# A change to a kernel

A Trainium2 kernel in Tile. Each change is traced through the code before it is run; then its result is given, and at the end why.

## The inputs

From the reference program:

~~~python
D_MODEL = 2048
BATCH = 1
SEQ = 256
DEPTH = 2
W_CONV = D_MODEL // 2
HEAD_DIM = 64
N_Q_HEADS = (D_MODEL // 2) // HEAD_DIM
N_KV_HEADS = N_Q_HEADS // 4
GQA_GROUP = N_Q_HEADS // N_KV_HEADS
W_ATT = N_Q_HEADS * HEAD_DIM
W_KV = N_KV_HEADS * HEAD_DIM
W_MIX = W_CONV + W_ATT
IN_SPLITS = [W_CONV, W_CONV, W_CONV, W_ATT, W_KV, W_KV, W_ATT]
W_IN = sum(IN_SPLITS)
CONV_WIDTH = 31
CONV_PAD = CONV_WIDTH // 2
WINDOW = 128
BLK = 128
NUM_BUCKETS = 32
MAX_DISTANCE = 128
PLE_DIM = 256
EPS = 1e-6
NEG = -1e30
N_MIXERS = 2
BLOCK = 128
NEG_INF = -1e30
RMS_EPS = 1e-6
FOX_HEAD_DIM = 64
FOX_HEADS = D_MODEL // FOX_HEAD_DIM
FOX_WIDTH = FOX_HEADS * FOX_HEAD_DIM
FOX_IN = 4 * FOX_WIDTH + FOX_HEADS
SWA_HEAD_DIM = 64
SWA_Q_HEADS = D_MODEL // SWA_HEAD_DIM
SWA_KV_HEADS = SWA_Q_HEADS // 8
SWA_GROUP = SWA_Q_HEADS // SWA_KV_HEADS
SWA_WINDOW = 128
SWA_WIDTH = SWA_Q_HEADS * SWA_HEAD_DIM
SWA_KV_WIDTH = SWA_KV_HEADS * SWA_HEAD_DIM
ROPE_THETA = 500000.0
def setup_inputs(seed=0):
    out = dict(first_inputs(seed))
    for name, value in second_inputs(seed + 1).items():
        if name != "x":
            out[name + "_2"] = value
    return out
def setup_inputs(seed=0):
    import zlib
    import numpy as np
    out = dict(_drawn_inputs(seed))
    spreads = {}
    factors = {'norm_g': 5.873,
     'conv_b': 4.519,
     'cln_g': 7.49,
     'cln_b': 8.0,
     'sink': 8.0,
     'pe_g': 4.456,
     'norm_g_2': 6.484,
     'swa_sinks_2': 35.066,
     'final_g_2': 7.501}
    for name, (base, spread) in spreads.items():
        noise = np.random.default_rng([zlib.crc32(name.encode()), seed]).standard_normal(out[name].shape)
        drawn = base * np.exp(spread * noise) if base else spread * noise
        out[name] = __import__('jax').numpy.asarray(drawn.astype(out[name].dtype))
    for name, factor in factors.items():
        out[name] = (out[name] * factor).astype(out[name].dtype)
    return out
~~~

## The kernel

This version passes the check below.

~~~python
from contextlib import ExitStack
import numpy as np
import concourse.bass as bass
import concourse.tile as tile
from concourse import mybir
from concourse._compat import with_exitstack
from concourse.masks import make_identity
F32 = mybir.dt.float32
F32R = mybir.dt.float32r
AF = mybir.ActivationFunctionType
ALU = mybir.AluOpType
PSUM = bass.MemoryType.PSUM
DRAM = bass.MemoryType.DRAM
P = 128
T = 256
D = 2048
KC = D // P
NP = KC // 2
EPS = 1e-6
NEG = -1e30
TAPS = 31
PAD = TAPS // 2
AW = T + 2 * PAD
ROPE_HALF = 8
ROPE_THETA = 500000.0
CONV_PER_TICK = 4
WAIT_P, WAIT_V = 4, 2
@with_exitstack
def block_kernel(ctx: ExitStack, tc: tile.TileContext, I, out):
    nc = tc.nc
    V, A, G, PE = nc.vector, nc.scalar, nc.gpsimd, nc.tensor
    def pool(name, bufs, **kw):
        return ctx.enter_context(tc.tile_pool(name=name, bufs=bufs, **kw))
    cp = pool("const", 1)
    hp = pool("state", 1)
    opp = pool("operand", 1)
    wp = pool("weights", 1)
    ap_ = pool("attn", 1)
    sp = pool("small", 2)
    pp = pool("psum", 1, space=PSUM)
    dp = pool("dram", 1, space=DRAM)
    def work(name, shape=(P, 2, T)):
        return ap_.tile(list(shape), F32, tag=name, bufs=3 if name == "t" else 2, name=name)
    def mm_bank():
        return pp.tile([P, 2, T], F32, tag="mm", bufs=2, name="mm")
    def s_bank():
        return pp.tile([P, 2, T], F32, tag="s", bufs=2, name="s")
    def pt_bank():
        return pp.tile([P, 2, T], F32, tag="pt", bufs=2, name="pt")
    def o_bank():
        return pp.tile([P, 2, T], F32, tag="o", bufs=1, name="o")
    def cv_bank():
        return pp.tile([P, 2, T], F32, tag="cv", bufs=1, name="cv")
    def op_pair():
        hi = opp.tile([P, 2, T], F32R, tag="oh", bufs=12, name="oh")
        lo = opp.tile([P, 2, T], F32R, tag="ol", bufs=12, name="ol")
        return hi, lo
    background = []
    def start(gen, delay=0):
        background.append([delay, gen])
    def tick():
        for item in list(background):
            item[0] -= 1
            while item[0] <= 0:
                try:
                    item[0] = next(item[1])
                except StopIteration:
                    background.remove(item)
                    break
    def drain(gens=None):
        while any(gens is None or item[1] in gens for item in background):
            tick()
    h = [hp.tile([P, 2, T], F32, tag=f"h{j}", name=f"h{j}") for j in range(NP)]
    vec = cp.tile([P, 8, KC], F32, name="vec")
    cvec = cp.tile([P, 3, 2, 8], F32, name="cvec")
    sinkb = cp.tile([P, 2, 16], F32, name="sinkb")
    ssinkb = cp.tile([P, 32], F32, name="ssinkb")
    nsinkb = cp.tile([P, 2, 16], F32, name="nsinkb")
    nssinkb = cp.tile([P, 32], F32, name="nssinkb")
    bf = cp.tile([32, 1], F32, name="bf")
    mask = cp.tile([P, T], F32, name="mask")
    rbx = cp.tile([33, 16], F32, name="rbx")
    selr = cp.tile([P, 32], F32, name="selr")
    sel = cp.tile([P, 32], F32R, name="sel")
    ident = cp.tile([P, P], F32, name="ident")
    ones = cp.tile([P, 2], F32, name="ones")
    onesq = cp.tile([P, P], F32, name="onesq")
    cwh = cp.tile([P, 2, 8, TAPS], F32, name="cwh")
    chalf = cp.tile([P, 3, 2, 8], F32, name="chalf")
    peh = cp.tile([P, 2, KC], F32, name="peh")
    fgn = cp.tile([P, KC], F32, name="fgn")
    bd = dp.tile([16, 512], F32, name="bd")
    bdr = dp.tile([16, P, 512], F32, name="bdr")
    def load_h(js):
        for j in js:
            nc.sync.dma_start(out=h[j], in_=I["x"][:, 2 * j:2 * j + 2, :])
    def load_consts():
        nc.sync.dma_start(out=cvec, in_=I["cvec"])
        cw = work("t", (P, 2, 8, TAPS))
        nc.sync.dma_start(out=cw, in_=I["convw"])
        V.tensor_scalar(out=cwh, in0=cw, scalar1=0.5, scalar2=None, op0=ALU.mult)
        V.tensor_scalar(out=chalf, in0=cvec, scalar1=0.5, scalar2=None, op0=ALU.mult)
    def load_more_consts():
        onehot = work("t", (33, 512))
        nc.sync.dma_start(out=onehot, in_=I["onehot"])
        nc.sync.dma_start(out=rbx[0:32, :], in_=I["rel_bias"])
        nc.sync.dma_start(out=sinkb, in_=I["sink"][None, :, :].broadcast_to([P, 2, 16]))
        nc.sync.dma_start(out=ssinkb, in_=I["swa_sinks_2"][0:1, :].broadcast_to([P, 32]))
        nc.sync.dma_start(out=bf, in_=I["bf"])
        nc.sync.dma_start(out=mask, in_=I["cmask"])
        nc.sync.dma_start(out=selr, in_=I["sel"])
        V.tensor_scalar(out=nsinkb, in0=sinkb, scalar1=-1.0, scalar2=None, op0=ALU.mult)
        V.tensor_scalar(out=nssinkb, in0=ssinkb, scalar1=-1.0, scalar2=None, op0=ALU.mult)
        V.tensor_scalar(out=peh, in0=vec[:, 2:4, :], scalar1=0.5, scalar2=None, op0=ALU.mult)
        V.tensor_tensor(out=fgn, in0=vec[:, 4, :], in1=vec[:, 5, :], op=ALU.mult)
        V.tensor_copy(out=sel, in_=selr)
        yield 2
        ps = o_bank()
        PE.matmul(out=ps[0:16].rearrange("p a t -> p (a t)"), lhsT=rbx, rhs=onehot,
                  start=True, stop=True)
        brow = work("t", (16, 512))
        V.tensor_copy(out=brow, in_=ps[0:16].rearrange("p a t -> p (a t)"))
        nc.sync.dma_start(out=bd, in_=brow)
        for g in range(4):
            yield 2
            nc.sync.dma_start(out=bdr[4 * g:4 * g + 4].rearrange("h p t -> p h t"),
                              in_=bd[None, 4 * g:4 * g + 4, :].broadcast_to([P, 4, 512]))
    def load_bias(g2):
        b = ap_.tile([P, 2, 3 * P], F32, tag="bias", bufs=2, name="bias")
        base = bdr[2 * g2:2 * g2 + 2]
        src = bass.AP(tensor=base.tensor, offset=base.offset + 127,
                      ap=[[511, P], [512 * P, 2], [1, 3 * P]])
        nc.sync.dma_start(out=b, in_=src)
        return b
    count = [0]
    early = {}
    def load_unit(src):
        raw = wp.tile([P, 1024], F32, tag="wraw", bufs=4, name="wraw")
        nc.sync.dma_start(out=raw, in_=src)
        return raw
    def unit(src, pool_every, key=None):
        raw = early.pop(key) if key in early else load_unit(src)
        hi = wp.tile([P, 1024], F32R, tag="whi", bufs=3, name="whi")
        lo = wp.tile([P, 1024], F32R, tag="wlo", bufs=3, name="wlo")
        A.copy(out=hi, in_=raw)
        count[0] += 1
        eng = G if pool_every and count[0] % pool_every == 0 else V
        eng.tensor_tensor(out=lo, in0=raw, in1=hi.bitcast(F32), op=ALU.subtract)
        return hi, lo
    def gemm_half(ps, w, chunk, a, kh, op, pool_every, first, last):
        hi, lo = unit(w[chunk, kh], pool_every, key=(w.tensor.name, w.offset, chunk, kh))
        for k in range(8):
            c = kh * 8 + k
            xh, xl = op[c // 2][0][:, c % 2, :], op[c // 2][1][:, c % 2, :]
            PE.matmul(out=ps[:, a, :], lhsT=hi[:, k * P:(k + 1) * P], rhs=xh,
                      start=(first and k == 0), stop=False)
            PE.matmul(out=ps[:, a, :], lhsT=hi[:, k * P:(k + 1) * P], rhs=xl,
                      start=False, stop=False)
        for k in range(8):
            c = kh * 8 + k
            xh = op[c // 2][0][:, c % 2, :]
            PE.matmul(out=ps[:, a, :], lhsT=lo[:, k * P:(k + 1) * P], rhs=xh,
                      start=False, stop=(last and k == 7))
        tick()
    def gemm_pair(w, pair, op, pool_every, khs=(0, 1)):
        ps = mm_bank()
        for a in range(2):
            for n, kh in enumerate(khs):
                gemm_half(ps, w, 2 * pair + a, a, kh, op, pool_every, n == 0, n == 1)
        return ps
    def gemm_two_pairs(w, pairs, op, pool_every, khs=(0, 1), before_second=None):
        ps = [mm_bank(), mm_bank()]
        order = [(0, 0, 0), (1, 0, 0), (0, 0, 1), (0, 1, 0), (0, 1, 1), (1, 0, 1), (1, 1, 0),
                 (1, 1, 1)]
        for i, (b, a, n) in enumerate(order):
            if n == 1 and before_second is not None:
                before_second()
                before_second = None
            gemm_half(ps[b], w, 2 * pairs[b] + a, a, khs[n], op, pool_every, n == 0, n == 1)
            if i == 4:
                yield ps[0]
        yield ps[1]
    def gemm_all(w, op, pool_every, khs=(0, 1), before_second=None):
        yield from gemm_two_pairs(w, (0, 1), op, pool_every, khs, before_second)
        for j in range(2, NP):
            yield gemm_pair(w, j, op, pool_every, khs)
    def gemm_tok(w, op, pool_every, second):
        pss = [mm_bank()[:, 0, :], second()[:, 0, :]]
        for u in range(4):
            hi, lo = unit(w[u], pool_every)
            for k in range(4):
                c = 4 * u + k
                for t in range(2):
                    xh = op[c // 2][0][:, c % 2, t * P:(t + 1) * P]
                    xl = op[c // 2][1][:, c % 2, t * P:(t + 1) * P]
                    wh, wl = hi[:, k * T:(k + 1) * T], lo[:, k * T:(k + 1) * T]
                    PE.matmul(out=pss[t], lhsT=xh, rhs=wh, start=(c == 0), stop=False)
                    PE.matmul(out=pss[t], lhsT=xl, rhs=wh, start=False, stop=False)
                    PE.matmul(out=pss[t], lhsT=xh, rhs=wl, start=False, stop=(c == KC - 1))
            tick()
        return pss
    def bc2(t):
        return t[:, None, :].broadcast_to([P, 2, T])
    def times_R(ps, R):
        z = work("z")
        V.tensor_tensor(out=z, in0=ps, in1=bc2(R), op=ALU.mult)
        return z
    def split_into(hi, lo, src, scale=None):
        if scale is None:
            A.copy(out=hi, in_=src)
            V.tensor_tensor(out=lo, in0=src, in1=hi.bitcast(F32), op=ALU.subtract)
        else:
            A.activation(out=hi, in_=src, func=AF.Copy, scale=scale)
            V.scalar_tensor_tensor(out=lo, in0=src, scalar=scale, in1=hi.bitcast(F32),
                                   op0=ALU.mult, op1=ALU.subtract)
    def split(src, scale=None):
        hi, lo = op_pair()
        split_into(hi, lo, src, scale)
        return hi, lo
    def scaled_split(src, gcols, on_dve=False):
        hi, lo = op_pair()
        for a in range(2):
            g = gcols[:, a:a + 1]
            if on_dve:
                V.tensor_scalar(out=hi[:, a, :], in0=src[:, a, :], scalar1=g, scalar2=None,
                                op0=ALU.mult)
            else:
                A.activation(out=hi[:, a, :], in_=src[:, a, :], func=AF.Copy, scale=g)
            V.scalar_tensor_tensor(out=lo[:, a, :], in0=src[:, a, :], scalar=g,
                                   in1=hi[:, a, :].bitcast(F32), op0=ALU.mult,
                                   op1=ALU.subtract)
        return hi, lo
    class SumSq:
        def __init__(self, tag="acc"):
            self.tag, self.acc = tag, None
        def add(self, src, gcols=None):
            first = self.acc is None
            if first:
                self.acc = ap_.tile([P, 2, T], F32, tag=self.tag, bufs=1, name="acc")
                sq = self.acc
            else:
                sq = work("t")
            if gcols is None:
                A.activation(out=sq, in_=src, func=AF.Square)
            else:
                for a in range(2):
                    A.activation(out=sq[:, a, :], in_=src[:, a, :], func=AF.Square,
                                 scale=gcols[:, a:a + 1])
            if not first:
                V.tensor_tensor(out=self.acc, in0=self.acc, in1=sq, op=ALU.add)
        def fold(self):
            V.tensor_tensor(out=self.acc[:, 0, :], in0=self.acc[:, 0, :], in1=self.acc[:, 1, :],
                            op=ALU.add)
        def add_chunk(self, src):
            sq = work("t", (P, T))
            A.activation(out=sq, in_=src, func=AF.Square)
            V.tensor_tensor(out=self.acc[:, 0, :], in0=self.acc[:, 0, :], in1=sq, op=ALU.add)
        def token_sums(self):
            ps = o_bank()
            for t in range(2):
                PE.matmul(out=ps[:, 0, 2 * t:2 * t + 2], lhsT=self.acc[:, 0, t * P:(t + 1) * P],
                          rhs=ones, start=True, stop=True)
            return ps[:, 0, 0:4:2]
    def rsqrt_small(v, n):
        y = sp.tile([P, n], F32, tag="rs_y", bufs=4, name="rs_y")
        iv, iy = v.bitcast(mybir.dt.int32), y.bitcast(mybir.dt.int32)
        V.tensor_scalar(out=iy, in0=iv, scalar1=1, scalar2=None, op0=ALU.arith_shift_right)
        V.tensor_scalar(out=iy, in0=iy, scalar1=-1, scalar2=0x5F3759DF, op0=ALU.mult, op1=ALU.add)
        for _ in range(3):
            t1 = sp.tile([P, n], F32, tag="rs_t", bufs=4, name="rs_t")
            V.tensor_tensor(out=t1, in0=y, in1=y, op=ALU.mult)
            V.scalar_tensor_tensor(out=t1, in0=t1, scalar=-0.5, in1=v, op0=ALU.mult, op1=ALU.mult)
            y2 = sp.tile([P, n], F32, tag="rs_y", bufs=4, name="rs_y")
            V.scalar_tensor_tensor(out=y2, in0=t1, scalar=1.5, in1=y, op0=ALU.add, op1=ALU.mult)
            y = y2
        return y
    def mean_eps(ps, n, extra=None):
        v = sp.tile([P, 2], F32, tag="rs_v", bufs=2, name="rs_v")
        if extra is not None:
            u = sp.tile([P, 2], F32, tag="rs_u", bufs=2, name="rs_u")
            V.tensor_tensor(out=u, in0=ps, in1=extra, op=ALU.mult)
            ps = u
        V.tensor_scalar(out=v, in0=ps, scalar1=1.0 / n, scalar2=EPS, op0=ALU.mult, op1=ALU.add)
        return v
    def to_rows(col, R):
        ps = o_bank()
        for t in range(2):
            PE.transpose(out=ps[:, 0, t * P:(t + 1) * P],
                         in_=col[:, t:t + 1].broadcast_to([P, P]), identity=ident)
        A.copy(out=R, in_=ps[:, 0, :])
    def row_tile(name):
        return ap_.tile([P, T], F32, tag="R", bufs=4, name=name)
    def norm_gen(ss, n, box, wait=(1, 2)):
        ss.fold()
        yield wait[0]
        box[0] = rsqrt_small(mean_eps(ss.token_sums(), n), 2)
        yield wait[1]
        R = row_tile("R")
        to_rows(box[0], R)
        box[1] = R
    def silu2(ps, R, name):
        z = times_R(ps, R)
        t = work("t")
        A.activation(out=t, in_=z, func=AF.Tanh, scale=0.5)
        g = work(name)
        V.scalar_tensor_tensor(out=g, in0=t, scalar=1.0, in1=z, op0=ALU.add, op1=ALU.mult)
        return g
    vv = ap_.tile([P, 3072], F32R, tag="vv", name="vv")
    vg = vv[:, 0:2560].rearrange("p (k g s d) -> p k g s d", k=2, g=4, s=5)
    vh, vl = (vv[:, 1536 * i:1536 * i + 1536].rearrange("p (k c s d) -> p k c s d", k=2, c=4, s=3)
              for i in range(2))
    kdh = ap_.tile([P, 2, 4, T], F32R, tag="kdh", name="kdh")
    kdl = ap_.tile([P, 4, T], F32R, tag="kdl", name="kdl")
    def attend_gen(q, k_of, c, mask_of, keys, gate, dst, vA=None, vB=None, shared_v=None,
                   sink=None, nsink=None, extra=None):
        sc = [s_bank(), s_bank()]
        for qt in range(2):
            n = keys[qt]
            qs = slice(qt * P, (qt + 1) * P)
            for hh in range(2):
                PE.matmul(out=sc[hh][:, qt, 0:n], lhsT=q[:, 2 * c + hh, qs],
                          rhs=k_of(hh)[0][:, 0:n], start=True, stop=False)
            for hh in range(2):
                r = slice(64 * hh, 64 * hh + 64)
                PE.matmul(out=sc[hh][:, qt, 0:n], lhsT=q[r, 2 * c + hh, qs],
                          rhs=k_of(hh)[1][:, 0:n], start=False, stop=(extra is None))
            if extra is not None:
                for hh in range(2):
                    l, r = extra(hh)
                    PE.matmul(out=sc[hh][:, qt, 0:n], lhsT=l, rhs=r[:, 0:n], start=False, stop=True)
        pr = ap_.tile([P, 2, 2, T], F32, tag="pr", bufs=2, name="pr")
        mx = sp.tile([P, 2, 2], F32, tag="mx", bufs=2, name="mx")
        for hh in range(2):
            for qt in range(2):
                n = keys[qt]
                V.tensor_tensor_reduce(out=pr[:, hh, qt, 0:n], in0=sc[hh][:, qt, 0:n],
                                       in1=mask_of(hh, qt), scale=1.0, scalar=NEG, op0=ALU.add,
                                       op1=ALU.max, accum_out=mx[:, hh, qt:qt + 1])
        negm = sp.tile([P, 2, 2], F32, tag="negm", bufs=2, name="negm")
        if sink is None:
            V.tensor_scalar(out=negm, in0=mx, scalar1=-1.0, scalar2=None, op0=ALU.mult)
        else:
            V.scalar_tensor_tensor(out=negm, in0=mx, scalar=-1.0,
                                   in1=nsink[:, :, None].broadcast_to([P, 2, 2]),
                                   op0=ALU.mult, op1=ALU.min)
        sm = sp.tile([P, 2, 2], F32, tag="sm", bufs=2, name="sm")
        for hh in range(2):
            for qt in range(2):
                n = keys[qt]
                A.activation(out=pr[:, hh, qt, 0:n], in_=pr[:, hh, qt, 0:n], func=AF.Exp,
                             bias=negm[:, hh, qt:qt + 1], accum_out=sm[:, hh, qt:qt + 1])
        if sink is not None:
            es = sp.tile([P, 2, 2], F32, tag="es", bufs=2, name="es")
            V.tensor_tensor(out=es, in0=negm, in1=sink[:, :, None].broadcast_to([P, 2, 2]),
                            op=ALU.add)
            A.activation(out=es, in_=es, func=AF.Exp)
            V.tensor_tensor(out=sm, in0=sm, in1=es, op=ALU.add)
        rd = sp.tile([P, 2, 2], F32, tag="rd", bufs=2, name="rd")
        V.reciprocal(out=rd, in_=sm)
        for hh in range(2):
            for qt in range(2):
                n = keys[qt]
                V.tensor_scalar(out=pr[:, hh, qt, 0:n], in0=pr[:, hh, qt, 0:n],
                                scalar1=rd[:, hh, qt:qt + 1], scalar2=None, op0=ALU.mult)
        yield WAIT_P
        pth, ptl = [], []
        for hh in range(2):
            ps = pt_bank()
            for kt in range(2):
                for qt in range(2):
                    if kt * P >= keys[qt]:
                        continue
                    PE.transpose(out=ps[:, kt, qt * P:(qt + 1) * P],
                                 in_=pr[:, hh, qt, kt * P:(kt + 1) * P], identity=ident)
            ph = ap_.tile([P, 2, T], F32R, tag="pth", bufs=2, name="pth")
            pl = ap_.tile([P, 2, T], F32R, tag="ptl", bufs=2, name="ptl")
            psf, phf, plf = (x.rearrange("p a t -> p (a t)") for x in (ps, ph, pl))
            spans = [(0, 512)] if keys[0] == T else [(0, 256), (384, 512)]
            for a, b in spans:
                A.copy(out=phf[:, a:b], in_=psf[:, a:b])
                V.tensor_tensor(out=plf[:, a:b], in0=psf[:, a:b], in1=phf[:, a:b].bitcast(F32),
                                op=ALU.subtract)
            pth.append(ph)
            ptl.append(pl)
        yield WAIT_V
        while gate[0] is None:
            yield 1
        gate_c = gate[0][:, c, :]
        o = o_bank()
        y = ap_.tile([P, T], F32, tag="y", bufs=2, name="y")
        if shared_v is None:
            todo = []
            for kt in range(2):
                q0 = 0 if kt * P < keys[0] else P
                for hh, v in ((0, vA), (1, vB)):
                    wh, wl = v(kt)
                    todo += [(o[:, 0, q0:], wh, pth[hh][:, kt, q0:]),
                             (o[:, 0, q0:], wh, ptl[hh][:, kt, q0:]),
                             (o[:, 0, q0:], wl, pth[hh][:, kt, q0:])]
            for n, (oo, l, r) in enumerate(todo):
                PE.matmul(out=oo, lhsT=l, rhs=r, start=(n == 0), stop=(n == len(todo) - 1))
            V.tensor_tensor(out=y, in0=o[:, 0, :], in1=gate_c, op=ALU.mult)
        else:
            for hh in range(2):
                for kt in range(2):
                    q0 = 0 if kt * P < keys[0] else P
                    l1 = shared_v(kt)[:, 64 + 64 * hh:192 + 64 * hh]
                    l2 = shared_v(kt)[:, 192 - 192 * hh:320 - 192 * hh]
                    PE.matmul(out=o[:, hh, q0:], lhsT=l1, rhs=pth[hh][:, kt, q0:],
                              start=(kt == 0), stop=False)
                    PE.matmul(out=o[:, hh, q0:], lhsT=l2, rhs=ptl[hh][:, kt, q0:], start=False,
                              stop=(kt == 1))
            ylo = ap_.tile([P, T], F32, tag="ylo", bufs=2, name="ylo")
            for hh in range(2):
                r = slice(64 * hh, 64 * hh + 64)
                A.copy(out=ylo[r], in_=o[64 - 64 * hh:128 - 64 * hh, hh, :])
                V.tensor_tensor(out=y[r], in0=o[r, hh, :], in1=ylo[r], op=ALU.add)
            V.tensor_tensor(out=y, in0=y, in1=gate_c, op=ALU.mult)
        split_into(dst[0][:, c, :], dst[1][:, c, :], y, 0.5)
    def q_stack(src):
        q = ap_.tile([P, 4, T], F32R, tag="q", bufs=2, name="q")
        for hh in range(2):
            r = slice(64 * hh, 64 * hh + 64)
            o = slice(64 - 64 * hh, 128 - 64 * hh)
            A.activation(out=q[r, hh::2, :], in_=src[r], func=AF.Copy, scale=0.125)
            V.scalar_tensor_tensor(out=q[o, hh::2, :], in0=src[r], scalar=0.125,
                                   in1=q[r, hh::2, :].bitcast(F32), op0=ALU.mult,
                                   op1=ALU.subtract)
        return q
    def zero_v():
        G.memset(vv.bitcast(F32), 0.0)
    def kdup(ks):
        hi, lo = kdh[:, 0], kdl
        for s in range(2):
            r = slice(64 * s, 64 * s + 64)
            o = slice(64 - 64 * s, 128 - 64 * s)
            A.copy(out=hi[r, s::2, :], in_=ks[r])
            V.tensor_tensor(out=lo[r, s::2, :], in0=ks[r], in1=hi[r, s::2, :].bitcast(F32),
                            op=ALU.subtract)
            A.copy(out=hi[o, s::2, :], in_=ks[r])
            V.tensor_copy(out=lo[o, s::2, :], in_=lo[r, s::2, :].bitcast(F32))
    def k_gqa(g):
        return lambda hh: (kdh[:, 0, g, :], kdl[64 * hh:64 * hh + 64, g, :])
    def v_gqa(pss, rcol):
        for t in range(2):
            src = pss[t].rearrange("p (g d) -> p g d", g=4)
            for s in (1, 3):
                A.activation(out=vg[:, t, :, s, :], in_=src, func=AF.Copy, scale=rcol[:, t:t + 1])
            V.scalar_tensor_tensor(out=vg[:, t, :, 2, :], in0=src, scalar=rcol[:, t:t + 1],
                                   in1=vg[:, t, :, 1, :].bitcast(F32), op0=ALU.mult,
                                   op1=ALU.subtract)
    def v_gqa_op(g):
        return lambda kt: vg[:, kt, g].rearrange("p s d -> p (s d)")
    class Next:
        def __init__(self, gcols, second=None):
            self.op, self.ss, self.gcols = [], SumSq("acc"), gcols
            self.second = second
            self.ss2 = SumSq("acc2") if second is not None else None
        def operand(self, j, on_dve=False):
            self.op.append(scaled_split(h[j], self.gcols[:, 2 * j:2 * j + 2], on_dve))
        def squares(self, j):
            self.ss.add(h[j])
            if self.second is not None:
                self.ss2.add(h[j], self.second[:, 2 * j:2 * j + 2])
        def __call__(self, j):
            self.operand(j)
            self.squares(j)
    def layer1(i, cur, nxt, PW=1, PO=3):
        w = I["w_in"][i]
        xop = cur.op
        VAL, GLU, AZ, Q, K, BZ = 0, 4, 8, 12, 16, 17
        apad = hp.tile([P, 8, AW], F32, tag="apad", name="apad")
        G.memset(apad[:, :, 0:PAD], 0.0)
        G.memset(apad[:, :, PAD + T:], 0.0)
        acc = [hp.tile([P, 2, T], F32, tag=f"ca{j}", name="ca") for j in range(4)]
        box = [None, None]
        if i:
            start(norm_gen(cur.ss, D, box))
        conv_ready = [0]
        def conv_gen():
            for j in range(4):
                while conv_ready[0] <= j:
                    yield 1
                cv = cv_bank()
                n = 0
                for tap in range(TAPS):
                    for a in range(2):
                        c = 2 * j + a
                        src = apad[:, c, tap:tap + T]
                        wt = cwh[:, i, c, tap:tap + 1]
                        if tap == 0:
                            V.tensor_scalar(out=cv[:, a, :], in0=src, scalar1=wt,
                                            scalar2=cvec[:, 0, i, c:c + 1], op0=ALU.mult,
                                            op1=ALU.add)
                        else:
                            V.scalar_tensor_tensor(out=cv[:, a, :], in0=src, scalar=wt,
                                                   in1=cv[:, a, :], op0=ALU.mult, op1=ALU.add)
                        n += 1
                        if n % CONV_PER_TICK == 0:
                            yield 1
                A.copy(out=acc[j], in_=cv)
            s = work("t")
            V.tensor_tensor(out=s, in0=acc[0], in1=acc[1], op=ALU.add)
            for j in range(2, 4):
                V.tensor_tensor(out=s, in0=s, in1=acc[j], op=ALU.add)
            yield 2
            ps = o_bank()
            for a in range(2):
                PE.matmul(out=ps[:, 0, :], lhsT=onesq, rhs=s[:, a, :], start=(a == 0),
                          stop=(a == 1))
            mu = row_tile("mu")
            A.activation(out=mu, in_=ps[:, 0, :], func=AF.Copy, scale=1.0 / 1024)
            lss = SumSq("acc2")
            for j in range(4):
                V.tensor_tensor(out=acc[j], in0=acc[j], in1=bc2(mu), op=ALU.subtract)
                lss.add(acc[j])
            lbox = [None, None]
            yield 1
            yield from norm_gen(lss, 1024, lbox)
            for j in range(4):
                V.tensor_tensor(out=acc[j], in0=acc[j], in1=bc2(lbox[1]), op=ALU.mult)
                t = work("t")
                for a in range(2):
                    c = 2 * j + a
                    A.activation(out=t[:, a, :], in_=acc[j][:, a, :], func=AF.Tanh,
                                 scale=chalf[:, 1, i, c:c + 1], bias=chalf[:, 2, i, c:c + 1])
                    V.tensor_scalar(out=acc[j][:, a, :], in0=acc[j][:, a, :],
                                    scalar1=cvec[:, 1, i, c:c + 1], scalar2=cvec[:, 2, i, c:c + 1],
                                    op0=ALU.mult, op1=ALU.add)
                V.scalar_tensor_tensor(out=acc[j], in0=t, scalar=1.0, in1=acc[j], op0=ALU.add,
                                       op1=ALU.mult)
                yield 1
        def conv_in(j, first=False):
            if first:
                pg, pv = None, None
                for ps in gemm_two_pairs(w, (GLU + j, VAL + j), xop, PW,
                                         before_second=lambda: None):
                    if pg is None:
                        pg = ps
                        if box[1] is None and not i:
                            pass
                        z = times_R(pg, box[1])
                        t = work("t")
                        A.activation(out=t, in_=z, func=AF.Tanh, scale=0.5)
                    else:
                        pv = ps
            else:
                pg = gemm_pair(w, GLU + j, xop, PW)
                z = times_R(pg, box[1])
                t = work("t")
                A.activation(out=t, in_=z, func=AF.Tanh, scale=0.5)
                pv = gemm_pair(w, VAL + j, xop, PW)
            z2 = times_R(pv, box[1])
            V.scalar_tensor_tensor(out=apad[:, 2 * j:2 * j + 2, PAD:PAD + T], in0=t, scalar=1.0,
                                   in1=z2, op0=ALU.add, op1=ALU.mult)
            conv_ready[0] = j + 1
        ybs, agens = [], []
        def attend(j):
            bias = [load_bias(2 * j), load_bias(2 * j + 1)]
            q = q_stack(times_R(gemm_pair(w, Q + j, xop, PW), box[1]))
            gate = [None]
            dst = op_pair()
            for c in range(2):
                hd = 4 * j + 2 * c
                b = bias[c]
                g = attend_gen(q, k_gqa(j), c,
                               lambda hh, qt, b=b: b[:, hh, P - P * qt:P - P * qt + T], (T, T),
                               gate, dst, shared_v=v_gqa_op(j), sink=sinkb[:, i, hd:hd + 2],
                               nsink=nsinkb[:, i, hd:hd + 2])
                start(g, 2 + 2 * c)
                agens.append(g)
            gate[0] = silu2(gemm_pair(w, BZ + j, xop, PW), box[1], "gate")
            ybs.append(dst)
        ea = [None]
        e = [None] * NP
        ess = SumSq("acc2")
        pq = [None]
        def ple_units(us, bank):
            if pq[0] is None:
                z = work("z")
                nc.sync.dma_start(out=z, in_=I["p"][i])
                pq[0] = ap_.tile([P, 4, T], F32R, tag="q", bufs=2, name="pq")
                split_into(pq[0][:, 0:2, :], pq[0][:, 2:4, :], z)
                yield 1
            ph, pl = pq[0][:, 0:2, :], pq[0][:, 2:4, :]
            for u in us:
                hi, lo = unit(I["w_pe"][i, u], PO)
                hi = hi.rearrange("p (k n) -> p k n", k=2)
                lo = lo.rearrange("p (k n) -> p k n", k=2)
                for b in range(2):
                    ps = bank()
                    for a in range(2):
                        cs = slice((2 * b + a) * P, (2 * b + a + 1) * P)
                        for k in range(2):
                            PE.matmul(out=ps[:, a, :], lhsT=hi[:, k, cs], rhs=ph[:, k, :],
                                      start=(k == 0), stop=False)
                            PE.matmul(out=ps[:, a, :], lhsT=hi[:, k, cs], rhs=pl[:, k, :],
                                      start=False, stop=False)
                            PE.matmul(out=ps[:, a, :], lhsT=lo[:, k, cs], rhs=ph[:, k, :],
                                      start=False, stop=(k == 1))
                    j = 2 * u + b
                    V.tensor_copy(out=e[j], in_=ps)
                    ess.add(ps)
                    yield 1
        def ple_late():
            yield from ple_units((2, 3), cv_bank)
            eb = [None, None]
            yield from norm_gen(ess, D, eb)
            for j in range(NP):
                for a in range(2):
                    V.scalar_tensor_tensor(out=e[j][:, a, :], in0=e[j][:, a, :],
                                           scalar=peh[:, i, 2 * j + a:2 * j + a + 1], in1=eb[1],
                                           op0=ALU.mult, op1=ALU.mult)
                yield 1
        if i == 0:
            gl = [None]
            def first_norm():
                for j in range(NP):
                    cur.squares(j)
                yield 1
                load_consts()
                yield from norm_gen(cur.ss, D, box, (1, 1))
                start(load_more_consts())
            start(first_norm())
        conv_in(0, first=True)
        cg = conv_gen()
        start(cg)
        kdup(times_R(gemm_pair(w, K, xop, PW), box[1]))
        v_gqa(gemm_tok(I["w_v"][i], xop, PW, s_bank), box[0])
        conv_in(1)
        attend(0)
        conv_in(2)
        conv_in(3)
        attend(1)
        attend(2)
        attend(3)
        for j in range(4):
            ps = gemm_pair(w, AZ + j, xop, PW)
            if j == 0:
                drain([cg])
                et = hp.tile([P, 4, 2, T], F32, tag="apad", name="ea")
                e[0:4] = [et[:, k] for k in range(4)]
                pg = ple_units((0, 1), cv_bank)
                start(pg, 1)
            g = silu2(ps, box[1], "gate")
            V.tensor_tensor(out=acc[j], in0=g, in1=acc[j], op=ALU.mult)
        drain(agens + [pg])
        yas = [split(acc[j], 0.25) for j in range(4)]
        e[4:8] = [hp.tile([P, 2, T], F32, tag=f"ca{j}", name="eb") for j in range(4)]
        yop = yas + ybs
        pl = ple_late()
        start(pl, 3)
        pop = []
        for j, ps in enumerate(gemm_all(I["w_out"][i], yop, PO, khs=(1, 0))):
            V.tensor_tensor(out=h[j], in0=ps, in1=h[j], op=ALU.add)
            pop.append(split(h[j]))
        drain([pl])
        for j, ps in enumerate(gemm_all(I["w_pg"][i], pop, PO)):
            t = work("t")
            A.activation(out=t, in_=ps, func=AF.Tanh, scale=0.5)
            V.scalar_tensor_tensor(out=t, in0=t, scalar=1.0, in1=e[j], op0=ALU.add, op1=ALU.mult)
            V.tensor_tensor(out=h[j], in0=h[j], in1=t, op=ALU.add)
            nxt(j)
    ctx.enter_context(tc.manual_schedule(engines={mybir.EngineType.PE}))
    nc.sync.dma_start(out=vec, in_=I["vec"])
    load_h(range(0, 4))
    wn = I["w_in"][0]
    for ch, kh in ((8, 0), (0, 0)):
        early[(wn.tensor.name, wn.offset, ch, kh)] = load_unit(wn[ch, kh])
    load_h(range(4, 8))
    make_identity(nc, ident)
    V.memset(ones, 1.0)
    V.memset(onesq, 1.0)
    V.memset(rbx[32:33, :], 1.0)
    zero_v()
    n0 = Next(vec[:, 0, :])
    for j in range(NP):
        n0.operand(j, on_dve=(j % 2 == 1))
    n1 = Next(vec[:, 1, :])
    layer1(0, n0, n1)
    n2 = Next(fgn, vec[:, 4, :])
    layer1(1, n1, n2)
    CK = (P, T)
    causal = lambda hh, qt: mask[:, P:T] if qt == 0 else mask
    PW, PO = 2, 3
    def y_pairs():
        eh = hp.tile([P, 4, 2, T], F32R, tag="apad", name="yh")
        return [op_pair() if j < 4 else
                (eh[:, j - 4], hp.tile([P, 2, T], F32R, tag=f"ca{j - 4}", name="yl"))
                for j in range(NP)]
    xop = n2.op
    R1 = row_tile("R1")
    R = row_tile("R")
    rcol = sp.tile([P, 2], F32, tag="rcol", name="rcol")
    def fox_norm():
        n2.ss.fold()
        n2.ss2.fold()
        yield 1
        c1 = rsqrt_small(mean_eps(n2.ss.token_sums(), D), 2)
        c1sq = sp.tile([P, 2], F32, tag="c1sq", name="c1sq")
        V.tensor_tensor(out=c1sq, in0=c1, in1=c1, op=ALU.mult)
        c2 = rsqrt_small(mean_eps(n2.ss2.token_sums(), D, extra=c1sq), 2)
        V.tensor_tensor(out=rcol, in0=c1, in1=c2, op=ALU.mult)
        yield 3
        to_rows(rcol, R)
        to_rows(c1, R1)
        zero_v()
    cneg = ap_.tile([P, T], F32R, tag="bias", bufs=2, name="cneg")
    def forget_gates():
        fraw = wp.tile([P, 1024], F32, tag="wraw", bufs=4, name="wraw")
        nc.sync.dma_start(out=fraw[:, 0:512], in_=I["w_f"])
        V.memset(fraw[:, 512:608], 0.0)
        fhi = wp.tile([P, 1024], F32R, tag="whi", bufs=3, name="whi")
        flo = wp.tile([P, 1024], F32R, tag="wlo", bufs=3, name="wlo")
        A.copy(out=fhi[:, 0:608], in_=fraw[:, 0:608])
        V.tensor_tensor(out=flo[:, 0:608], in0=fraw[:, 0:608], in1=fhi[:, 0:608].bitcast(F32),
                        op=ALU.subtract)
        fp = cv_bank()
        for c in range(KC):
            xh, xl = xop[c // 2][0][:, c % 2, :], xop[c // 2][1][:, c % 2, :]
            fh, fl = (x[:, 32 * c:32 * c + P] for x in (fhi, flo))
            PE.matmul(out=fp[:, 0, :], lhsT=fh, rhs=xh, start=(c == 0), stop=False)
            PE.matmul(out=fp[:, 0, :], lhsT=fh, rhs=xl, start=False, stop=False)
            PE.matmul(out=fp[:, 0, :], lhsT=fl, rhs=xh, start=False, stop=(c == KC - 1))
        fz = work("z", (32, T))
        V.tensor_tensor(out=fz, in0=fp[0:32, 0, :], in1=R[0:32, :], op=ALU.mult)
        V.tensor_scalar(out=fz, in0=fz, scalar1=bf[:, 0:1], scalar2=None, op0=ALU.add)
        fa = work("t", (32, T))
        A.activation(out=fa, in_=fz, func=AF.Abs)
        A.activation(out=fa, in_=fa, func=AF.Exp, scale=-1.0)
        A.activation(out=fa, in_=fa, func=AF.Ln, bias=1.0)
        V.tensor_scalar(out=fz, in0=fz, scalar1=0.0, scalar2=None, op0=ALU.min)
        V.tensor_tensor(out=fa, in0=fa, in1=fz, op=ALU.subtract)
        cur, nxt = fa, fz
        s = 1
        while s < T:
            V.tensor_copy(out=nxt[:, 0:s], in_=cur[:, 0:s])
            V.tensor_tensor(out=nxt[:, s:], in0=cur[:, s:], in1=cur[:, 0:T - s], op=ALU.add)
            cur, nxt = nxt, cur
            s *= 2
        for b in (0, 64):
            A.copy(out=cneg[b:b + 32, :], in_=cur)
            V.tensor_tensor(out=cneg[b + 32:b + 64, :], in0=cur, in1=cneg[0:32, :].bitcast(F32),
                            op=ALU.subtract)
    start(fox_norm())
    w = I["w_fox"]
    yop = y_pairs()
    def k_split(ps, b):
        ks = times_R(ps, R)
        kh, kl = kdh[:, b], kdl[:, 2 * b:2 * b + 2, :]
        for hh in range(2):
            r = slice(64 * hh, 64 * hh + 64)
            o = slice(64 - 64 * hh, 128 - 64 * hh)
            A.copy(out=kh[r, hh::2, :], in_=ks[r])
            V.tensor_tensor(out=kl[r], in0=ks[r], in1=kh[r, hh::2, :].bitcast(F32),
                            op=ALU.subtract)
            A.copy(out=kh[o, hh::2, :], in_=ks[r])
        return kh, kl
    for j in range(NP):
        b = j % 2
        if j == 0:
            qk = gemm_two_pairs(w, (0, 8), xop, PW)
            q = q_stack(times_R(next(qk), R))
            kh, kl = k_split(next(qk), b)
        else:
            q = q_stack(times_R(gemm_pair(w, j, xop, PW), R))
            kh, kl = k_split(gemm_pair(w, 8 + j, xop, PW), b)
        if j == 0:
            forget_gates()
        gate = [None]
        for c in range(2):
            hd = 4 * j + 2 * c
            k_of = lambda hh, c=c, kh=kh, kl=kl: (kh[:, 2 * c + hh, :],
                                                  kl[64 * hh:64 * hh + 64, c, :])
            vA, vB = (lambda kt, x=x, n=2 * b + c: tuple(
                v[:, kt, n].rearrange("p s d -> p (s d)")[:, x:x + P] for v in (vh, vl))
                for x in (0, 64))
            start(attend_gen(q, k_of, c, causal, CK, gate, yop[j], vA=vA, vB=vB,
                             extra=lambda hh, hd=hd: (
                                 sel[64 * hh:64 * hh + 64, hd + hh:hd + hh + 1]
                                 .broadcast_to([64, P]), cneg[64 * hh:64 * hh + 64])),
                  (2 if j else 4) + 2 * c)
        pss = gemm_tok(I["w_foxv"][j], xop, PW, cv_bank)
        for t in range(2):
            for c in range(2):
                src = pss[t].rearrange("p (c h d) -> p c h d", c=2, h=2)[:, c]
                dh, dl = (x[:, t, 2 * b + c, 0::2, :] for x in (vh, vl))
                A.activation(out=dh, in_=src, func=AF.Copy, scale=rcol[:, t:t + 1])
                V.scalar_tensor_tensor(out=dl, in0=src, scalar=rcol[:, t:t + 1],
                                       in1=dh.bitcast(F32), op0=ALU.mult, op1=ALU.subtract)
        gate[0] = silu2(gemm_pair(w, 16 + j, xop, PW), R, "gate")
        for a in range(2):
            V.scalar_tensor_tensor(out=h[j][:, a, :], in0=h[j][:, a, :],
                                   scalar=vec[:, 4, 2 * j + a:2 * j + a + 1], in1=R1,
                                   op0=ALU.mult, op1=ALU.mult)
    n3 = Next(vec[:, 6, :])
    for j, ps in enumerate(gemm_all(I["w_fox_out"], yop, PO, before_second=drain)):
        V.tensor_tensor(out=h[j], in0=ps, in1=h[j], op=ALU.add)
        n3(j)
    xop = n3.op
    box = [None, None]
    ropec = ap_.tile([P, T], F32, tag="bias", bufs=2, name="ropec")
    ropes = ap_.tile([P, T], F32, tag="bias", bufs=2, name="ropes")
    nc.sync.dma_start(out=mask, in_=I["smask"])
    nc.sync.dma_start(out=ropec, in_=I["ropec"])
    nc.sync.dma_start(out=ropes, in_=I["ropes"])
    def swa_norm():
        yield from norm_gen(n3.ss, D, box)
        V.tensor_tensor(out=ropec, in0=ropec, in1=box[1], op=ALU.mult)
        V.tensor_tensor(out=ropes, in0=ropes, in1=box[1], op=ALU.mult)
        zero_v()
    start(swa_norm())
    shuf = list(range(8, 16)) + list(range(0, 8)) + list(range(16, 32))
    def rope(ps):
        sh = work("t")
        V.stream_shuffle(out=sh, in_=ps, mask=shuf)
        z = work("z")
        V.tensor_tensor(out=z, in0=ps, in1=bc2(ropec), op=ALU.mult)
        V.tensor_tensor(out=sh, in0=sh, in1=bc2(ropes), op=ALU.mult)
        V.tensor_tensor(out=z, in0=z, in1=sh, op=ALU.add)
        return z
    w = I["w_swa"]
    yop = y_pairs()
    kq = gemm_two_pairs(w, (8, 0), xop, PW)
    kdup(rope(next(kq)))
    q0 = q_stack(rope(next(kq)))
    v_gqa(gemm_tok(I["w_swav"], xop, PW, cv_bank), box[0])
    for j in range(NP):
        q = q_stack(rope(gemm_pair(w, j, xop, PW))) if j else q0
        gate = [None]
        for c in range(2):
            hd = 4 * j + 2 * c
            start(attend_gen(q, k_gqa(j // 2), c, causal, CK, gate, yop[j],
                             shared_v=v_gqa_op(j // 2), sink=ssinkb[:, hd:hd + 2],
                             nsink=nssinkb[:, hd:hd + 2]), (2 if j else 1) + 2 * c)
        gate[0] = silu2(gemm_pair(w, 9 + j, xop, PW), box[1], "gate")
    fss = SumSq("acc")
    for j, ps in enumerate(gemm_all(I["w_swa_out"], yop, PO, before_second=drain)):
        if j < NP - 1:
            V.tensor_tensor(out=h[j], in0=ps, in1=h[j], op=ALU.add)
            fss.add(h[j])
            if j == NP - 2:
                fss.fold()
        else:
            for a in range(2):
                V.tensor_tensor(out=h[j][:, a, :], in0=ps[:, a, :], in1=h[j][:, a, :], op=ALU.add)
                fss.add_chunk(h[j][:, a, :])
        for a in range(2):
            A.activation(out=h[j][:, a, :], in_=h[j][:, a, :], func=AF.Copy,
                         scale=vec[:, 7, 2 * j + a:2 * j + a + 1])
    col = rsqrt_small(mean_eps(fss.token_sums(), D), 2)
    R = row_tile("R")
    to_rows(col, R)
    for j in range(NP):
        eng = G if j % 3 == 2 else V
        eng.tensor_tensor(out=h[j], in0=h[j], in1=bc2(R), op=ALU.mult)
        nc.sync.dma_start(out=out[:, 2 * j:2 * j + 2, :], in_=h[j])
def _consts():
    f32 = np.float32
    half, me = 16, 8
    rel = np.arange(512) - 255
    n = np.abs(rel)
    large = me + (np.log(np.maximum(n, 1) / me) / np.log(128 / me) * (half - me)).astype(np.int32)
    bucket = (rel > 0) * half + np.where(n < me, n, np.minimum(large, half - 1))
    onehot = np.zeros((33, 512), f32)
    inside = n <= 128
    onehot[bucket[inside], np.arange(512)[inside]] = 1.0
    onehot[32, ~inside] = NEG
    q = np.arange(P)[:, None]
    k = np.arange(P)[None, :]
    tri = np.where(k <= q, 0.0, NEG)
    cmask = np.concatenate([np.zeros((P, P)), tri], 1).astype(f32)
    smask = np.concatenate([np.where(k > q, 0.0, NEG), tri], 1).astype(f32)
    inv = f32(ROPE_THETA) ** (-np.arange(ROPE_HALF, dtype=f32) / f32(ROPE_HALF))
    ang = (np.arange(T, dtype=f32)[None, :] * inv.astype(f32)[:, None]).astype(f32)
    cos, sin = np.cos(ang).astype(f32), np.sin(ang).astype(f32)
    ropec, ropes = np.ones((P, T), f32), np.zeros((P, T), f32)
    for b in (0, 64):
        ropec[b:b + 8], ropec[b + 8:b + 16] = cos, cos
        ropes[b:b + 8], ropes[b + 8:b + 16] = -sin, sin
    sel = np.concatenate([np.eye(32, dtype=f32)] * 4, 0)
    return dict(onehot=onehot, cmask=cmask, smask=smask, ropec=ropec, ropes=ropes, sel=sel)
def _chunks(w):
    n = w.shape[1] // P
    return np.ascontiguousarray(
        w.reshape(2, 8, P, n, P).transpose(3, 0, 2, 1, 4).reshape(n, 2, P, 8 * P))
def _wide(w):
    n = w.shape[1] // T
    return np.ascontiguousarray(
        w.reshape(4, 4, P, n, T).transpose(3, 0, 2, 1, 4).reshape(n, 4, P, 4 * T))
def _cols(v):
    v = v.reshape(*v.shape[:-1], v.shape[-1] // P, P)
    return np.ascontiguousarray(np.moveaxis(v, -1, 0))
def kernel(**inputs):
    import concourse.bacc as bacc
    from concourse.bass_utils import run_bass_kernel_spmd
    a = {k: np.asarray(v) for k, v in inputs.items()}
    wi, fw, sw = a["w_in"], a["fox_w_in_2"][0], a["swa_w_in_2"][0]
    arr = {
        "x": np.ascontiguousarray(a["x"][0].T.reshape(KC, P, T).transpose(1, 0, 2)),
        "p": np.ascontiguousarray(
            a["p"][:, 0].transpose(0, 2, 1).reshape(2, 2, P, T).transpose(0, 2, 1, 3)),
        "vec": _cols(np.concatenate([a["norm_g"], a["pe_g"], a["final_g"][None], a["norm_g_2"],
                                     a["final_g_2"][None]], 0)),
        "cvec": _cols(np.stack([a["conv_b"], a["cln_g"], a["cln_b"]], 0)),
        "convw": np.ascontiguousarray(
            a["conv_w"].reshape(2, TAPS, 8, P).transpose(3, 0, 2, 1)),
        "sink": a["sink"],
        "swa_sinks_2": a["swa_sinks_2"],
        "bf": np.ascontiguousarray(a["fox_b_f_2"].reshape(32, 1)),
        "rel_bias": a["rel_bias"],
        "w_in": np.stack([_chunks(np.concatenate([wi[i][:, 0:4352], wi[i][:, 4608:]], 1))
                          for i in range(2)]),
        "w_v": np.stack([_wide(wi[i][:, 4352:4608])[0] for i in range(2)]),
        "w_out": np.stack([_chunks(a["w_out"][i]) for i in range(2)]),
        "w_pg": np.stack([_chunks(a["w_pg"][i]) for i in range(2)]),
        "w_pe": np.ascontiguousarray(
            a["w_pe"].reshape(2, 2, P, 4, 512).transpose(0, 3, 2, 1, 4).reshape(2, 4, P, 1024)),
        "w_fox": _chunks(np.concatenate([fw[:, 0:4096], fw[:, 6144:8192]], 1)),
        "w_foxv": _wide(fw[:, 4096:6144]),
        "w_f": np.ascontiguousarray(
            fw[:, 8192:8224].reshape(KC, P, 32).transpose(1, 0, 2).reshape(P, KC * 32)),
        "w_fox_out": _chunks(a["fox_w_out_2"][0]),
        "w_swa": _chunks(np.concatenate([sw[:, 0:2304], sw[:, 2560:]], 1)),
        "w_swav": _wide(sw[:, 2304:2560])[0],
        "w_swa_out": _chunks(a["swa_w_out_2"][0]),
    }
    arr.update(_consts())
    nc = bacc.Bacc("TRN2", target_bir_lowering=False, num_devices=1)
    ins, arrays = {}, {}
    for name, v in arr.items():
        v = np.ascontiguousarray(v)
        arrays[f"in_{name}"] = v
        ins[name] = nc.dram_tensor(f"in_{name}", v.shape, mybir.dt.from_np(v.dtype),
                                   kind="ExternalInput").ap()
    out = nc.dram_tensor("out_0", (P, KC, T), F32, kind="ExternalOutput").ap()
    with tile.TileContext(nc) as tc:
        block_kernel(tc, ins, out)
    r = run_bass_kernel_spmd(nc, [arrays], core_ids=[0])
    got = r.results[0]["out_0"]
    return np.ascontiguousarray(got.transpose(1, 0, 2).reshape(D, T).T)[None]
~~~

## The check

Each version is built for the chip and then run in the instruction-level simulator with its race detector on. The run must end, and the outputs must be finite and agree with the reference within bounds. A version can fail by a data race, a semaphore race, a deadlock, NaN or inf, wrong values, a read of memory that it has not written, or a refusal by the build. The simulator fills memory that was never written with NaN and refuses most reads of bytes that still belong to an earlier tile. Tile gives a tile its slot at its first write; tiles of one tag take their slots in the order in which the code first writes them, while other ready work may be reordered; a deadlock over slots is found when the kernel is built. The race detector takes semaphore waits and drains, with what follows from them, as order. Queue order serves between TensorE's matmuls and transposes, except in the row-tile case below; on another engine it does not order a compute instruction's write after an earlier compute instruction's read, whatever the distance. It also counts as data races, when nothing orders them, two engines on one PSUM bank and 32-partition quadrant, reads included; two matmuls from different row tiles of one tiling mode into one bank and quadrant; and two Pool instructions in which different Q7 cores both read or both write the same 16 partitions, the cores being counted from each operand's start partition. A wait on an engine's compute instruction covers its earlier compute instructions. Most reads of SBUF or PSUM bytes last written under another tensor's name are refused, padding included.

## Change 1, to the kernel above

~~~diff
--- before.py
+++ after.py
@@ -122,7 +122,7 @@
         V.tensor_copy(out=brow, in_=ps[0:16].rearrange("p a t -> p (a t)"))
         nc.sync.dma_start(out=bd, in_=brow)
         for g in range(4):
-            yield 2
+            yield 5
             nc.sync.dma_start(out=bdr[4 * g:4 * g + 4].rearrange("h p t -> p h t"),
                               in_=bd[None, 4 * g:4 * g + 4, :].broadcast_to([P, 4, 512]))
     def load_bias(g2):
@@ -503,7 +503,7 @@
             V.tensor_tensor(out=s, in0=acc[0], in1=acc[1], op=ALU.add)
             for j in range(2, 4):
                 V.tensor_tensor(out=s, in0=s, in1=acc[j], op=ALU.add)
-            yield 2
+            yield 3
             ps = o_bank()
             for a in range(2):
                 PE.matmul(out=ps[:, 0, :], lhsT=onesq, rhs=s[:, a, :], start=(a == 0),
@@ -515,8 +515,7 @@
                 V.tensor_tensor(out=acc[j], in0=acc[j], in1=bc2(mu), op=ALU.subtract)
                 lss.add(acc[j])
             lbox = [None, None]
-            yield 1
-            yield from norm_gen(lss, 1024, lbox)
+            yield from norm_gen(lss, 1024, lbox, (3, 3))
             for j in range(4):
                 V.tensor_tensor(out=acc[j], in0=acc[j], in1=bc2(lbox[1]), op=ALU.mult)
                 t = work("t")
@@ -581,7 +580,7 @@
                 nc.sync.dma_start(out=z, in_=I["p"][i])
                 pq[0] = ap_.tile([P, 4, T], F32R, tag="q", bufs=2, name="pq")
                 split_into(pq[0][:, 0:2, :], pq[0][:, 2:4, :], z)
-                yield 1
+                yield 3
             ph, pl = pq[0][:, 0:2, :], pq[0][:, 2:4, :]
             for u in us:
                 hi, lo = unit(I["w_pe"][i, u], PO)
@@ -635,14 +634,17 @@
         attend(2)
         attend(3)
         for j in range(4):
-            ps = gemm_pair(w, AZ + j, xop, PW)
+            g = silu2(gemm_pair(w, AZ + j, xop, PW), box[1], "gate")
             if j == 0:
+                g0 = g
+                continue
+            if j == 1:
                 drain([cg])
+                V.tensor_tensor(out=acc[0], in0=g0, in1=acc[0], op=ALU.mult)
                 et = hp.tile([P, 4, 2, T], F32, tag="apad", name="ea")
                 e[0:4] = [et[:, k] for k in range(4)]
                 pg = ple_units((0, 1), cv_bank)
                 start(pg, 1)
-            g = silu2(ps, box[1], "gate")
             V.tensor_tensor(out=acc[j], in0=g, in1=acc[j], op=ALU.mult)
         drain(agens + [pg])
         yas = [split(acc[j], 0.25) for j in range(4)]
@@ -663,11 +665,12 @@
             nxt(j)
     ctx.enter_context(tc.manual_schedule(engines={mybir.EngineType.PE}))
     nc.sync.dma_start(out=vec, in_=I["vec"])
-    load_h(range(0, 4))
     wn = I["w_in"][0]
-    for ch, kh in ((8, 0), (0, 0)):
-        early[(wn.tensor.name, wn.offset, ch, kh)] = load_unit(wn[ch, kh])
-    load_h(range(4, 8))
+    load_h([0])
+    early[(wn.tensor.name, wn.offset, 8, 0)] = load_unit(wn[8, 0])
+    load_h([1, 2, 3])
+    early[(wn.tensor.name, wn.offset, 0, 0)] = load_unit(wn[0, 0])
+    load_h([4, 5, 6, 7])
     make_identity(nc, ident)
     V.memset(ones, 1.0)
     V.memset(onesq, 1.0)
@@ -695,13 +698,13 @@
     def fox_norm():
         n2.ss.fold()
         n2.ss2.fold()
-        yield 1
+        yield 2
         c1 = rsqrt_small(mean_eps(n2.ss.token_sums(), D), 2)
         c1sq = sp.tile([P, 2], F32, tag="c1sq", name="c1sq")
         V.tensor_tensor(out=c1sq, in0=c1, in1=c1, op=ALU.mult)
         c2 = rsqrt_small(mean_eps(n2.ss2.token_sums(), D, extra=c1sq), 2)
         V.tensor_tensor(out=rcol, in0=c1, in1=c2, op=ALU.mult)
-        yield 3
+        yield 2
         to_rows(rcol, R)
         to_rows(c1, R1)
         zero_v()
@@ -823,16 +826,17 @@
     yop = y_pairs()
     kq = gemm_two_pairs(w, (8, 0), xop, PW)
     kdup(rope(next(kq)))
-    q0 = q_stack(rope(next(kq)))
+    q = q_stack(rope(next(kq)))
     v_gqa(gemm_tok(I["w_swav"], xop, PW, cv_bank), box[0])
     for j in range(NP):
-        q = q_stack(rope(gemm_pair(w, j, xop, PW))) if j else q0
         gate = [None]
         for c in range(2):
             hd = 4 * j + 2 * c
             start(attend_gen(q, k_gqa(j // 2), c, causal, CK, gate, yop[j],
                              shared_v=v_gqa_op(j // 2), sink=ssinkb[:, hd:hd + 2],
                              nsink=nssinkb[:, hd:hd + 2]), (2 if j else 1) + 2 * c)
+        if j < NP - 1:
+            q = q_stack(rope(gemm_pair(w, j + 1, xop, PW)))
         gate[0] = silu2(gemm_pair(w, 9 + j, xop, PW), box[1], "gate")
     fss = SumSq("acc")
     for j, ps in enumerate(gemm_all(I["w_swa_out"], yop, PO, before_second=drain)):
~~~

### Trace

1. The diff, hunk by hunk.
 a. `load_more_consts`: the gap between `bdr` broadcasts goes from `yield 2` to `yield 5` (DRAM tiles `bd`, `bdr`).
 b. `conv_gen`: `yield 3` between the sum `s` (tag t) and the `onesq` matmul. The extra `yield 1` goes and `norm_gen` waits (3, 3) (tags acc2, rs_y, R, o).
 c. `ple_units`: `yield 3` after `pq` (tag q) is made.
 d. AZ loop: `silu2` moves ahead of the drain, `g0` is kept over one trip, and drain, `et` and `pg` move to j=1 (tags gate, ca, apad, mm).
 e. Start: x and w_in DMAs are interleaved (wraw, h).
 f. `fox_norm`: waits go from 1, 3 to 2, 2 (rcol, R, R1).
 g. SWA loop: Q of j+1 is computed after the attends of j start (tags q, pth, pt, gate).

2. Hunk a. Is each `bdr` group written before `load_bias` reads it? Layer 0 ticks: `first_norm` runs at 1, 2, 3, 4 and starts `load_more_consts` in tick 4. The tick loops over a copy of the list, so the new generator runs first at 5, then 7 (`bd` stored), then g=0 at 12, g=1 at 17, g=2 at 22, g=3 at 27. The main line: conv_in(0) takes ticks 1-8, K 9-12, gemm_tok 13-16, conv_in(1) 17-24. attend(0) calls `load_bias` after tick 24 and reads heads 0-3, written at 12. attend(1) comes after conv_in(2) and conv_in(3), after tick 48, and g=3 came at 27. `onehot` and `brow` are finished by tick 7 as before. No read precedes its write.

3. Hunk b, timeline. Each `j` of the conv makes 62 ops, 15 yields. The first runs from tick 9 to 23. At 24 `conv_ready` is still 1, so j=1 starts at 25 and reaches n=60 at 39. At 40 `conv_ready` is 2, so j=2 runs from 41 to 55, and j=3 from 56 to 70. Tick 71 writes `s`, tick 74 issues `onesq`. attend(1) takes 49-56, attend(2) 57-64, attend(3) 65-72, AZ j=0 73-76, AZ j=1 77-80.
 Can `s` starve tag t (three slots)? Between 71 and 74 the only other t is that of attend(3)'s `silu2` after 72, read at once. Two slots are left for it.
 At 74: mu, subtraction, `lss.add`, then `ss.fold()` directly. The fold reads the complete accumulator through normal dependencies. Token sums come at 77, rows at 80.

4. Are acc2, rs_y and o safe over those longer waits? `lss` holds acc2 until its token sums at 77; `ess` writes acc2 first in `ple_units`, which is started only after `drain([cg])`. The last rs_y tile is held from 77 to 80 and no other `rsqrt_small` runs then. o is never kept over a yield: `token_sums` is consumed by `mean_eps` and `to_rows` by `A.copy` in the same segment. Tag R has four slots; box[1], mu and lbox[1] are three.

5. Hunk d, tag gate with two slots. attend(3) starts its generators after tick 68: c=0 scores at 70, transposes at 74, output at 76; c=1 at 72, 76, 78. Its gate is written after 72 and last read at 78. attend(2)'s gate was finished at 70. So after 76 `g0` takes the second slot. The j=1 gate is written after 80, when attend(3)'s is released by the output already issued at 78. The drain then runs ticks 81-84 and makes no gate tile. `acc[0]` times `g0` frees a slot before the j=2 `silu2` asks. In no state are three needed.

6. Does every acc get its product once, after the conv tail? j=0 continues; j=1 drains `cg`, multiplies `acc[0]` by `g0`, then falls through to `acc[1]` by its own g; j=2, 3 follow. `et` takes apad after all conv reads are traced. `e[0:4]` is set before `pg` starts. mm is released by `silu2` before the drain, less held than before.

7. Hunk c. `pg` starts after tick 84 with delay 1: `pq` at 85, units at 88 to 91, end at 92, the last AZ tick. `drain(agens + [pg])` covers any remainder. `pq` takes a q slot; attend(3)'s q was last read at 72. In `ple_late` `pq[0]` exists, so the new yield is not met. Layer 1 has box ready at tick 4 and the same conv timeline.

8. Hunk e. `gemm_two_pairs(w, (4, 0))` asks chunk 8 kh 0 first, then chunk 0 kh 0; the keys are unchanged and the tiles are made in that order. All h loads precede `n0.operand` in trace order. Two of four wraw slots are in use.

9. Hunk f. `fox_norm` runs at 1, 3, 5. Earlier it was 1, 2, 5. The first `next(qk)` returns after the fifth half, tick included, so R is written before `times_R`, and `zero_v` still precedes the v writes. `rcol` is read later still.

10. Hunk g, values. `attend_gen(q, ...)` binds q at the call, so the later rebinding does not reach it. j=0 uses the q from `kq`; trip j computes chunk pair j+1, up to 7. `k_gqa(j // 2)` and the gate lists are per trip.

11. Tag q, two slots. For j>0 with start S, scores are issued at S+2 and S+4. The Q pair of j+1 takes S+1 to S+4 and its `q_stack` follows. At that point q_j has had all its reads issued; q_{j+2} reuses its slot one trip later. No third is live.

12. Tag pth, two slots, with two tiles per generator. Gate is now set after S+8. c=0: transposes at S+6, check at S+8 finds None, output at S+9. c=1: transposes at S+8, output at S+10. Does c=1's `A.copy(out=ph)` close a cycle with c=0's output? The c=1 transposes need only the two pt banks, which c=0's copies have released. The copies wait for c=0's output matmuls; on TensorE only one gemm half stands between, which needs mm, whi and wlo. c=0's output needs gate, made by `silu2` from t, z and mm. None of these needs c=1's pth, and other ready work may pass the waiting copy. No cycle. The fox loop in the printed code has the same numbers (gemm_tok 4 plus gate 4, c=0 at 2, 6, 9, c=1 at 4, 8, 10).

13. j=0, delays 1 and 3: scores 1 and 3, transposes 5 and 7, both outputs at 9, c=0 first. pt stays full from 7 to 9; the next transposes are at 14. o passes from c=0 to c=1 after the multiply producing y. pr: c=1's is released by its transposes before the next scores at 10. Middle trips: outputs of j end at S+10, where c=0 of j+1 scores; s banks are free. Last trip j=7: no Q, gate after S+4, outputs at S+8 and S+10 through `before_second=drain`. The first halves of `w_swa_out` read only `yop[0..3]`, finished long before.

14. Weighing. Nothing found leads to a fault. No operand form, engine or size is new; only order and waits move. The riskiest new access is c=1's pth write in SWA while c=0 waits for gate, closed by `gate[0] = silu2(...)`, which depends on nothing of c=1. Next is the third gate tile in the AZ loop, closed by attend(3)'s output at tick 78. The forecast is a pass, with remaining doubt in slot scheduling.

Verdict before the run: it passes the check (chance of passing: 90 in 100).

### Result

The version passed the check.

## Why change 1 passed

A near version read memory that it had not written, or went out of bounds:

~~~text
RuntimeError: Attempt to read data for sbuf tensor R_12348 (id: 1547) accessed memory that's potentially conflicting with
  - mu_9410 (line 292, id: 1170)
~~~

From that version to this one:

~~~diff
--- before.py
+++ after.py
@@ -705,5 +705,5 @@
         c2 = rsqrt_small(mean_eps(n2.ss2.token_sums(), D, extra=c1sq), 2)
         V.tensor_tensor(out=rcol, in0=c1, in1=c2, op=ALU.mult)
-        yield 3
+        yield 2
         to_rows(rcol, R)
         to_rows(c1, R1)
~~~

The tightest margin is in `fox_norm`. Row tile `R` is named by `row_tile("R")` before the generator starts, but its first write is `to_rows(rcol, R)` inside the generator, which only a `tick()` advances. The first reader in the main line is `times_R(next(qk), R)`. `gemm_two_pairs` hands back its first bank at `if i == 4`, so exactly five halves and five ticks come first.

With `yield 2` and then `yield 2`, the generator runs at ticks 1, 3 and 5. The write is therefore traced inside the fifth tick, just before the read, and the dependency follows from it. The kernel before the change used 1 and 3, which gives ticks 1, 2 and 5: the same margin of none.

The near version had 2 and 3, so its rows came at tick 6, after `times_R` had been traced. The read of `R` then had no earlier write of that tile. The message names `R_12348` reading bytes that still conflict with `mu_9410`, a row tile of the same tag "R" from `conv_gen`. Only `yield 3` against `yield 2` separates the two versions.

The deciding rule comes from the code and the check: a read traced before its tile's first write gets no dependency on that write, and the simulator refuses the earlier tile's bytes.

On a chip. No chip run of this version is shown, and a pass in the simulator leaves that open.

The trace in hindsight. The forecast was right. One detail of step 13 is false, without effect on the verdict: in the `shared_v` branch the multiply by `gate_c` does not read `o`, whose last reader is the add `V.tensor_tensor(out=y[r], in0=o[r, hh, :], in1=ylo[r], op=ALU.add)`, so the bank passes on after that add. Step 9 decided it: "`fox_norm` runs at 1, 3, 5" and five halves before `next(qk)` returns both recount correctly, and that is the fault line of the near version. The closing step ranked pth and gate slots as riskiest and did not mention that step 9 has no tick to spare. The conv, gate, `pq` and SWA tick counts also recount correctly. The pass settles the open doubt about slot scheduling: the build found no deadlock over gate, q, pth or pt.

To carry over. When a generator's yields are retuned, sum them to the tick of each tile's first write and compare that with the ticks the main line makes before its first read. Here the write had to come by tick 5.
